# A change to a kernel

A Trainium2 kernel in raw Bass. Each change is traced through the code before it is run; then its result is given, and at the end why.

## The inputs

From the reference program:

~~~python
D_MODEL = 1024
BATCH = 1
SEQ = 256
DEPTH = 2
GRID_W = 64
CTX_LEN = 256
HEAD_DIM = 64
EPS = 1e-6
NEG = -1e30
FOURIER_WIDTH = D_MODEL // 2
FOURIER_GROUPS = 4
FOURIER_GROUP_CH = FOURIER_WIDTH // FOURIER_GROUPS
WIN_Q_HEADS = (D_MODEL // 2) // HEAD_DIM
WIN_KV_HEADS = 2
WIN_RADIUS = 128
WIN_BLOCK = 128
EV_IN_WIDTH = FOURIER_WIDTH + (WIN_Q_HEADS + 2 * WIN_KV_HEADS) * HEAD_DIM
EV_OUT_WIDTH = FOURIER_WIDTH + WIN_Q_HEADS * HEAD_DIM
NA_HEADS = D_MODEL // HEAD_DIM
NA_KH = 8
NA_KW = 16
ROPE_THETA = 10000.0
ROPE_FREQS = HEAD_DIM // 4
D_FF = ((8 * D_MODEL // 3 + 255) // 256) * 256
N_EVEN = (DEPTH + 1) // 2
N_ODD = DEPTH // 2
DEPTH_2 = 1
N_META = 16
D_HY = 512
HY_GROUPS = 8
HY_SHORT = 3
HY_EMB = 33
HY_BANDS = (HY_EMB - 1) // 2
HY_FFN = 64
HY_TARGET = 1e-2
HY_DECAY_HI = 0.3
HY_DECAY_LO = 1.5
D_RG = 1024
RG_HEADS = 8
RG_HEAD_DIM = D_RG // RG_HEADS
RG_CONV = 4
RG_C = 8.0
PEER_HEADS = 8
N_KEYS = 128
N_EXPERTS = N_KEYS * N_KEYS
D_KEY = 256
def setup_inputs(seed=0):
    out = dict(first_inputs(seed))
    for name, value in second_inputs(seed + 1).items():
        if name != "x":
            out[name + "_2"] = value
    return out
def setup_inputs(seed=0):
    import zlib
    import numpy as np
    out = dict(_drawn_inputs(seed))
    spreads = {}
    factors = {'norm1_g': 5.924,
     'norm2_g': 3.662,
     'ev_q_norm': 8.0,
     'ev_k_norm': 8.0,
     'ev_sink': 8.0,
     'od_q_norm': 8.0,
     'od_k_norm': 8.0,
     'od_rel_bias': 8.0,
     'g_final_2': 24.985,
     'b_gate_2': 54.832,
     'hy_freq_2': 37.477,
     'rg_gate_b_2': 200.0,
     'g_ffn_2': 200.0,
     'meta_2': 8.0,
     'g_mix_2': 8.0,
     'hy_conv_b_2': 8.0,
     'hy_w1_2': 2.699,
     'hy_b1_2': 2.699,
     'hy_w2_2': 2.814,
     'hy_b2_2': 3.702,
     'hy_w3_2': 2.704,
     'hy_b3_2': 3.581,
     'rg_conv_b_2': 64.0,
     'rg_gate_w_2': 18.192,
     'rg_lambda_2': 60.672}
    for name, (base, spread) in spreads.items():
        noise = np.random.default_rng([zlib.crc32(name.encode()), seed]).standard_normal(out[name].shape)
        drawn = base * np.exp(spread * noise) if base else spread * noise
        out[name] = __import__('jax').numpy.asarray(drawn.astype(out[name].dtype))
    for name, factor in factors.items():
        out[name] = (out[name] * factor).astype(out[name].dtype)
    return out
~~~

## The kernel

This version passes the check below. Parts that the changes do not touch are left out, as marked.

~~~python
from contextlib import ExitStack
import numpy as np
import concourse.bass as bass
from concourse import mybir
F32 = mybir.dt.float32
F32R = mybir.dt.float32r
U32 = mybir.dt.uint32
ALU = mybir.AluOpType
ACT = mybir.ActivationFunctionType
AX = mybir.AxisListType.X
P = 128
D = 1024
DC = D // P
L = 256
C = 256
T = L + C
QT = L // P
FF = 2816
FC = FF // P
HD = 64
EPS = 1e-6
NEG = -1e30
META = 16
LT = META + L
HY = 512
HC = HY // P
RC = 8
EMB = 33
HF = 64
FQ = 384
TTW = [128, 128, LT - 256]
KEYS = 128
AHEAD = 21
PH = 8
TOPK = 16
RING = 6
# ... lines 37 to 43 stand in the diff
          ("od_in", 24), ("ada1b", 32), ("od_out", 8), ("ffn_gu1", 2 * FC), ("ffn_d1", FC),
          ("w_in2a", 16), ("rg_gate0", 2), ("w_in2b", 12), ("w_in2c", 6), ("rg_gate1", 2), ("w_in2d", 10), ("rg_out", 8),
          ("hy_out", 4), ("w_out2", 8), ("wq", 16), ("peer0", AHEAD), ("peer", 2 * KEYS - AHEAD)]
SLOT = {}
_at = 0
for _n, _c in STREAM:
    SLOT[_n] = _at
    _at += _c
NSLOTS = _at
SPLIT = ("ev_in", "ffn_gu0", "ffn_d0", "od_in", "ffn_gu1", "ffn_d1", "w_in2a", "w_in2b", "w_in2c", "w_in2d", "peer")
ORD = {}
KIND = []
_n = [0, 0]
for _name, _c in STREAM:
    _k = _name in SPLIT
    ORD[_name] = _n[_k]
    for _i in range(_c):
        KIND.append((_k, _n[_k], _name, _i))
        _n[_k] += 1
TILES = [("ev_in", 10), ("ev_out", 8), ("ffn_gu0", 2 * FC), ("ffn_d0", 8), ("od_in", 24), ("od_out", 8),
         ("ffn_gu1", 2 * FC), ("ffn_d1", 8), ("w_in2a", 16), ("rg_gate0", 16), ("w_in2b", 12),
         ("w_in2c", 6), ("rg_gate1", 16), ("w_in2d", 10), ("rg_out", 8), ("hy_out", 8), ("w_out2", 8), ("wq", 16), ("peer0", AHEAD)]
TILE = {}
_at = 0
for _n, _c in TILES:
    TILE[_n] = _at
    _at += _c
PARAMS = [("c", 16), ("ada_b", 96), ("n1g", 16), ("n2g", 16), ("gmix", 8), ("gffn", 8), ("qkg", 4),
          ("sink", 8), ("hcw", 36), ("hcb", 12), ("hskip", 4), ("rcw", 64), ("rcb", 16), ("rgb", 32),
          ("rlam", 16), ("bgate", 16), ("hyb", 4)]
MIX = [(_n, _j) for _n in ("w_in2a", "w_in2b", "w_in2c", "w_in2d") for _j in range(dict(TILES)[_n])]
PAR = {}
_at = 0
for _n, _c in PARAMS:
    PAR[_n] = _at
    _at += _c
NPAR = _at
X0 = 0
H0 = 4096
V10 = 8192
P0 = 12288
SQ0 = 20480
R0 = 26624
SQ10, R10 = 24576, 25600
DFTE0 = 29184
MASKE0 = 30720
BIAS0 = 26624
ATT0 = 34816
COS0 = 40960
SIN0 = 41472
MASKO0 = 41984
SMALL0 = 42496
PR0 = 0
NP0 = 9792
N0 = 11968
RAW0 = 16320
PARTA0, PARTB0, PARTC0 = 30608, 38144, 42496
SQB0 = 14144
XC0, RG0, IG0, TG0, HFW0 = (14144 + 2176 * _i for _i in range(5))
FILT0 = 25024
HID0 = 26448
KF0 = 27536
KS0 = 32768
FCOS0 = 35840
FSIN0 = 36992
ICOS0 = 38144
ISIN0 = 38960
U0 = 14144
VX0 = 17408
UT0 = 18496
UF0 = KS0
YF0 = 0
YT0 = UT0
RGATE0 = 25024
MT0 = 14144
HR0 = 40320
# ... lines 120 to 125 stand in the diff
GF0 = 2048
FS0 = 3072
Q0, S0, S20, TS0, TI0, TIF0 = 0, 6144, 10240, 14336, 14848, 15360
CD0, CD20, CS0, CI0 = 15872, 19968, 24064, 24320
CH0, CL0, CHF0, CLF0, EQ0, EQ20 = 24576, 24832, 25088, 25344, 25600, 27648
E1F0, E2F0, GV0, GM0 = 29696, 29952, 30208, 30464
TAIL0 = 32768
SMALLS = [("ident", 128), ("ones", 128), ("block", 128), ("perm", 128), ("iota", 128), ("iota16", 16),
          ("pick", 12), ("strip", 4)]
SM = {}
_at = 0
for _n, _c in SMALLS:
    SM[_n] = _at
    _at += _c
NSM = _at
PAR0 = SMALL0 + NSM
MOD0 = PAR0 + NPAR
GA0 = MOD0 + 192
CS_0 = GA0 + 64
ST0 = CS_0 + DC * CONDW
RS0 = ST0 + 256
SP0 = RS0 + 512
NSMALL = SP0 + 96 - SMALL0
ATT = [dict(pairs=4, qt=4), dict(pairs=8, qt=2)]
UNITS = 32
PAIRS = UNITS // 2
def ada_strip(k, half):
    return (2 * k + k // 4 % 2) % 4 ^ half
def build(nc, t, out):
    with ExitStack() as ctx:
        small_zone = ctx.enter_context(nc.sbuf_tensor("small_zone", [P, NSMALL], F32))
        ring = ctx.enter_context(nc.sbuf_tensor("weight_ring", [P, RING * 1024], F32))
        with nc.sbuf_tensor("main_zone", [P, TAIL0], F32) as main_zone:
            with nc.sbuf_tensor("tail_zone", [P, SMALL0 - TAIL0], F32) as tail_zone:
                pass
        with nc.sbuf_tensor("residual_place", [P, H0], F32):
            with nc.sbuf_tensor("act_parts", [P, 2 * DC * T], F32R) as act_parts:
                with nc.sbuf_tensor("ffn_hidden_parts", [P, 2 * FC * T], F32R) as ffn_hidden_parts:
                    with nc.sbuf_tensor("first_w_parts", [P, PARTS * 2 * 1024], F32R) as first_w_parts:
                        pass
        with nc.sbuf_tensor("mixer_rows_place", [P, NP0], F32):
# ... lines 167 to 189 left out
        bank = [ctx.enter_context(nc.psum_tensor(f"bank{i}", [P, 512], F32)) for i in range(8)]
        def sem(name):
            return ctx.enter_context(nc.semaphore(name))
        def view(at, *dims, parts=P):
            n = int(np.prod(dims))
            if at >= SMALL0:
                v = small_zone[0:parts, at - SMALL0:at - SMALL0 + n]
            elif at >= TAIL0:
                assert at + n <= SMALL0
                v = tail_zone[0:parts, at - TAIL0:at - TAIL0 + n]
            else:
                assert at + n <= TAIL0
                v = main_zone[0:parts, at:at + n]
            if len(dims) == 2:
                return v.rearrange("p (a b) -> p a b", a=dims[0])
            if len(dims) == 3:
                return v.rearrange("p (a b c) -> p a b c", a=dims[0], b=dims[1])
            if len(dims) == 4:
                return v.rearrange("p (a b c d) -> p a b c d", a=dims[0], b=dims[1], c=dims[2])
            return v
# ... lines 210 to 213 left out
        ident, ones, block64, perm, iota = (small(n) for n in ("ident", "ones", "block", "perm", "iota"))
# ... lines 215 to 270 left out
        act_chain = sem("act_chain")
        dve_chain = sem("dve_chain")
        pool_chain = sem("pool_chain")
        hres_ready = sem("second_residual_ready")
        vx_ready = sem("hyena_product_ready")
        ut_ready = sem("hyena_input_transposed")
        ut_copied = sem("hyena_input_copied")
        hid_ready = sem("filter_hidden_ready")
        hid_arg = sem("filter_argument_ready")
        hid_sin = sem("filter_sine_ready")
        bias_row = sem("filter_bias_row_ready")
        scanned = sem("rg_scanned")
        filt_ready = sem("filter_taps_ready")
        filt_read = sem("filter_taps_read")
        filt_sums = sem("filter_sums_ready")
        dft_ready = sem("dft_ready")
        dft_copied = sem("dft_copied")
        spec_ready = sem("spectrum_ready")
        conv_ready = sem("long_conv_ready")
        hyena_done = sem("hyena_done")
        xc_ready = sem("rg_conv_ready")
        logs_ready = sem("rg_logs_ready")
        decay_ready = sem("rg_decay_ready")
        ratio_ready = sem("rg_ratio_ready")
        mult_ready = sem("rg_mult_ready")
        lam_exp = sem("lambda_exp_ready")
        lam_neg = sem("lambda_neg_ready")
        yr_ready = sem("rg_output_ready")
        merged = sem("merged_ready")
        ks_ready = sem("key_scores_ready")
        ks_copied = sem("key_scores_copied")
        cs_sub = sem("candidate_scores_shifted")
        cs_exp = sem("candidate_scores_exp")
        picks_ready = sem("picks_ready")
        picks_t = sem("picks_transposed")
        picks_copied = sem("picks_copied")
        oh1 = sem("first_one_hot_ready")
        oh2 = sem("second_one_hot_ready")
        keys_staged = sem("first_keys_staged")
        gate_psum = sem("expert_gates_summed")
        gate_copied = sem("expert_gates_copied")
# ... lines 312 to 317 stand in the diff
        parts_begun = sem("expert_blocks_begun")
        w_hi = sem("weight_high_parts")
        w_lo = sem("weight_low_parts")
        a_full = sem("activations_gated")
        a_hi = sem("activation_high_parts")
        eu_ready = sem("expert_products_ready")
        gelu_ready = sem("expert_gelu_ready")
        ea_ready = sem("expert_activations_ready")
        ev_used = sem("expert_activations_used")
        acc_ready = sem("expert_sum_ready")
        ysq_ready = sem("final_squares_ready")
        yvar_ready = sem("final_var_ready")
        ystd_ready = sem("final_std_ready")
        out_ready = sem("out_ready")
        out_done = sem("out_done")
        X = view(X0, DC, T)
        H = view(H0, DC, T)
        HR = view(HR0, DC, LT)
        N2 = view(N20, DC, L)
        raw = view(P0, DC, T)
        gate_act = view(COS0, 2, T)
        TERMS = ((0, 0), (0, 1), (1, 0))
        rstd = view(RS0, T)
        MOD = view(MOD0, 2, 48, 2)
        GA = view(GA0, 2, 2, DC, 2)
        cond = view(CS_0, DC, CONDW)
        ada_cols = [bank[7][:, 0:32], bank[7][:, 0:96], bank[7][:, 0:64]]
        ada_sums = [view(R0 + 1024, 2, 512), view(R0 + 1024, 2, 512), view(SQ10, 2, 512)]
        ADA_BANKS = [(0, 1), (6, 7), (6, 7)]
        PR = view(PR0, 44, LT)
        norms = [
            dict(src=X, n=T, out=H, sq=view(SQ0, DC, T), layer=0, which=0),
            dict(src=X, n=T, out=H, sq=view(SQ0, DC, T), layer=0, which=1),
            dict(src=X, n=T, out=H, sq=view(H0, DC, T), layer=1, which=0),
            dict(src=X[:, :, 0:L], n=L, out=H[:, :, 0:L], sq=view(SQ0, DC, L), layer=1, which=1),
            dict(src=HR, n=LT, out=view(RAW0, DC, LT), sq=view(SQB0, DC, LT), gain="gmix"),
            dict(src=HR[:, :, META:LT], n=L, out=N2, sq=view(SQB0, DC, L), gain="gffn"),
        ]
        BEFORE = {1: "ev_out", 2: "ffn_d0", 3: "od_out", 5: "w_out2"}
        def squared(k, c):
            return sum(DC if j in BEFORE else 1 for j in range(k)) + (c + 1 if k in BEFORE else 1)
# ... lines 359 to 366 left out
        bias = [[view(BIAS0 + (2 * qt + g) * 8 * L, 8, L) for g in range(2)] for qt in range(QT)]
        mask_o = view(MASKO0, QT, L)
        stat = view(ST0, 4, 2 * UNITS)
# ... lines 370 to 386 left out
        def _(sp):
# ... lines 388 to 401 left out
            while s < NSLOTS:
# ... lines 403 to 411 left out
                with sp.Fori(0, run // RING) as i:
                    for j in range(RING):
                        sp.wait_ge(sem_, i * RING + (v + j))
                        src = t["stream"][bass.ds(i * RING + (s + j), 1), :, :].rearrange("a p n -> p (a n)")
                        r = (s + j) % RING
                        sp.dma_start(ring[:, r * 1024:(r + 1) * 1024], src).then_inc(landed[r], 16)
# ... lines 418 to 423 left out
        def _(pe):
            def weights(s, i=None):
                v = 16 * (s // RING + 1)
                pe.wait_ge(landed[s % RING], v if i is None else i * 16 + v)
                return ring[:, (s % RING) * 1024:(s % RING + 1) * 1024].rearrange("p (k m) -> p k m", k=8)
            def bank_of(n, i=None):
                if n >= LB:
                    pe.wait_ge(tile_free, n - LB + 1 if i is None else i * RING + (n - LB + 1))
                return bank[n % LB]
            def project(name, count, rhs, w, start=0, until=None, normed_by=None):
                s0, n0 = SLOT[name], TILE[name]
                def tile(j, i=None):
                    wb = weights(s0 + j, i)
                    o = bank_of(n0 + j, i)
                    for k in range(DC):
                        if j == 0 and normed_by is not None:
# ... lines 440 to 449 left out
                if rounds >= 2:
                    with pe.Fori(0, rounds) as i:
# ... lines 452 to 509 left out
            def project_and_sum(name, rhs, w, k, phase=None):
                for m in range(DC):
                    project(name, DC, rhs, w, m, m + 1)
                    if m == 0 and phase is not None:
# ... lines 514 to 621 left out
            def split_block(n, i=None, parts=None):
                pe.wait_ge(w_lo, n + 1 if i is None else i * RING + (n + 1))
                return (fwp if parts is None else parts)[n % PARTS].rearrange("p h (k m) -> p h k m", k=DC)
# ... lines 625 to 636 left out
            def gate_up(l, w):
                name = f"ffn_gu{l}"
                rounds = 2 * FC // RING
                with pe.Fori(0, rounds) as i:
# ... lines 641 to 713 left out
            def dft(n):
                kind, f = n // 3, n % 3
                src = [ut, ut, ks[:, 0], ks[:, 1]][kind]
# ... lines 717 to 720 left out
                for tt in range(3):
                    mm = pe.matmul(bank[4 + k % 2][:, :], table[0:TTW[tt], tt, f * P:(f + 1) * P],
                                   src[0:TTW[tt], tt, :], start=(tt == 0), stop=(tt == 2))
# ... lines 724 to 800 left out
            packed("hy_out", DC, HC, lambda m, k: yh[:, k, META:LT], L)
            pe.wait_ge(merged, 1)
            project_and_sum("w_out2", MG, L, 5)
            q, kt_ = view(Q0, 16, L), view(KEYT0, 16, KEYS)
            def key_scores(g):
                evacuated(pe, "wq", 4 * g + 4)
                pe.wait_ge(keys_in, 16)
                for tt in range(QT):
                    n = QT * g + tt
                    if n >= 2:
                        pe.wait_ge(ks_copied, n - 1)
                    for j in range(4):
                        mm = pe.matmul(bank[4 + n % 2][:, j * KEYS:(j + 1) * KEYS], q[:, 4 * g + j, tt * P:(tt + 1) * P],
                                       kt_[:, 4 * g + j, :], start=True, stop=True)
                    mm.then_inc(ks_ready, 1)
            for j in range(16):
                project("wq", 16, N2, L, j, j + 1, normed_by=5)
                if j % 4 == 0 and j >= 4:
                    key_scores(j // 4 - 1)
            key_scores(3)
            pe.wait_ge(ks_copied, 8)
            acc = [bank[4 + n] for n in range(4)]
            for n in range(4):
                for j in range(4):
                    c, tt = (n % 2) * 4 + j, n // 2
                    mm = pe.matmul(acc[n][:, j * P:(j + 1) * P], HR[:, c, META + tt * P:META + (tt + 1) * P], ident,
                                   start=(j == 0), stop=False, skip_group_check=True)
            mm.then_inc(seeded, 1)
            project("peer0", AHEAD, N2, L)
            evacuated(pe, "peer0", AHEAD)
            pe.wait_ge(picks_ready, 1)
            for n, at in enumerate((E1F0, E2F0, GV0)):
                for tt in range(QT):
                    mm = pe.transpose(bank[n][:, tt * P:(tt + 1) * P], view(at, QT, P)[:, tt, :], ident)
                mm.then_inc(picks_t, 1)
            pe.wait_ge(picks_copied, 3)
            one1, one2 = view(OH10, 16, P), view(OH20, 16, P)
            def gate_tokens(i=None):
                def at(v, per):
                    return v if i is None else i * per + v
                for g in range(4):
# ... lines 842 to 847 stand in the diff
                    for j in range(4):
                        mm = pe.matmul(bank[g][:, j * P:(j + 1) * P], one1[:, 4 * g + j, :], one2[:, 4 * g + j, :],
                                       start=True, stop=True)
                    mm.then_inc(gate_psum, 1)
            gate_tokens()
            with pe.Fori(1, L // 16) as i:
                gate_tokens(i)
            pe.wait_ge(gate_copied, L // 4)
            pe.wait_ge(n2_split, 1)
            B = ORD["peer"]
            def up(e, b, i=None):
                pe.wait_ge(w_lo, B + b + 1 if i is None else i * RING + (B + b + 1))
                w = wp[(B + b) % PARTS].rearrange("p h (k m) -> p h k m", k=DC)
                for k in range(DC):
                    for n, (hw, hx) in enumerate(TERMS):
                        mm = pe.matmul(bank[e % 3][:, 0:L], w[:, hw, k, :], n2p[:, hx, k, :],
                                       start=(k == 0 and n == 0), stop=(k == DC - 1 and n == 2))
                        if k == 0 and n == 0:
                            mm.then_inc(parts_begun, 1)
                mm.then_inc(eu_ready, 1)
            def spread(e, b, i=None, last=False):
                pe.wait_ge(ea_ready, e + 1 if i is None else i * 3 + (e + 1))
                pe.wait_ge(w_lo, B + b + 1 if i is None else i * RING + (B + b + 1))
                for n in range(4):
                    for m, (ha, hw) in enumerate(TERMS):
                        mm = pe.matmul(acc[n][:, :], ap_[:, e % 3, ha, (n // 2) * P:(n // 2 + 1) * P],
                                       wp[(B + b) % PARTS][:, hw, (n % 2) * 512:(n % 2 + 1) * 512], start=False,
                                       stop=(last and m == 2), skip_group_check=True)
                        if n == 0 and m == 0:
                            mm.then_inc(parts_begun, 1)
                mm.then_inc(acc_ready if last else ev_used, 1)
            for e in range(AHEAD):
                spread(e, e)
            up(AHEAD, AHEAD)
            for e in range(AHEAD, AHEAD + 3):
                up(e + 1, 2 * e + 1 - AHEAD)
                spread(e, 2 * e + 2 - AHEAD)
            with pe.Fori(1, (KEYS - AHEAD) // 3) as i:
                for e in range(AHEAD, AHEAD + 3):
                    up(e + 1, 2 * e + 1 - AHEAD, i)
                    spread(e, 2 * e + 2 - AHEAD, i)
# ... lines 889 to 893 left out
        def _(act):
# ... lines 895 to 899 left out
            def square(k, c):
                evacuated(act, BEFORE[k], c + 1)
                act.activation(norms[k]["sq"][:, c, :], norms[k]["src"][:, c, :], ACT.Square).then_inc(squares_ready, 1)
            def ada_copy(phase):
                act.wait_ge(ada_rows, phase + 1)
                for half in range(2):
                    act.activation(ada_sums[phase][:, half, :], bank[ADA_BANKS[phase][half]][:, :],
                                   ACT.Copy).then_inc(ada_rows_copied, 1)
            def norm(k):
                d = norms[k]
                if k not in BEFORE:
# ... lines 911 to 916 left out
                    act.activation(d["sq"], d["src"], ACT.Square).then_inc(squares_ready, 1)
# ... lines 918 to 928 left out
                for c in range(DC):
                    act.wait_ge(scaled_ready, DC * k + c + 1)
                    if k == 4:
                        act.activation(n0p[:, 0, c, :], d["out"][:, c, :], ACT.Copy).then_inc(fin_hi, 1)
                        continue
                    for a, b, s in halves(d["n"]):
                        shift = MOD[:, d["layer"], 24 * d["which"] + c, s:s + 1]
                        last = act.activation(fin[:, 0, c, a:b], raw[:, c, a:b], ACT.Identity, bias=shift)
# ... lines 937 to 940 left out
            def project_in(l, name, j, first):
# ... lines 942 to 944 left out
                if first <= j < first + QKN[l]:
# ... lines 946 to 948 left out
                    act.activation(view(sq_at, w), b[:, 0:w], ACT.Square).then_inc(qk_squares, 1)
                n = L if l == 1 and j < 8 else T
                act.activation(projections[l][:, j, 0:n], b[:, 0:n], ACT.Copy).then_inc(tile_free, 1)
# ... lines 952 to 958 left out
            def v_copy(l, j):
# ... lines 960 to 963 left out
                act.activation(V[l][:, :, j, :], v_bank(l, j)[:, :].rearrange("p (k n) -> p k n", k=4),
                               ACT.Copy).then_inc(vt_copied, 1)
            def attention(l):
                u0 = l * PAIRS
                us = pairs(l)
                for i in range(PAIRS + 2):
                    if i < PAIRS:
                        n = keys_of(l, us[i][1])
                        for half in range(2):
# ... lines 973 to 975 left out
                            act.activation(e, e, ACT.Exp, bias=stat[:, 1, u:u + 1], accum_out=stat[:, 2, u:u + 1]).then_inc(exp_ready, 1)
                    j = i - 2
                    if 0 <= j < PAIRS:
                        n = keys_of(l, us[j][1]) // P
                        for half in range(2):
# ... lines 981 to 983 left out
                            act.activation(att_pt[:, j % 2, half, 0:n], bank[2 + half][:, 0:n * P].rearrange("p (k n) -> p k n", k=n),
                                           ACT.Copy).then_inc(pt_copied, 1)
            def high(name, b, i=None, parts=None):
                s, n = SLOT[name] + b, ORD[name] + b
                v = 16 * (s // RING + 1)
                act.wait_ge(landed[s % RING], v if i is None else i * 16 + v)
                if n >= PARTS:
                    act.wait_ge(parts_begun, n - PARTS + 2 if i is None else i * RING + (n - PARTS + 2))
                parts = fwp if parts is None else parts
                act.activation(parts[n % PARTS][:, 0, :], ring[:, (s % RING) * 1024:(s % RING + 1) * 1024],
                               ACT.Copy).then_inc(w_hi, 1)
# ... lines 995 to 1033 left out
            for u in range(9):
                if u < 8:
# ... lines 1036 to 1038 left out
                    act.activation(view(SQ0 + 4096 + 512 * (u % 2), 512), bank[4 + u % 2][:, :], ACT.Copy).then_inc(f1_copied, 1)
                if u >= 1:
                    v = u - 1
                    act.wait_ge(f2_ready, v + 1)
                    act.activation(H[:, v // 2, (v % 2) * L:(v % 2 + 1) * L], bank[2 + v % 2][:, 0:L], ACT.Copy).then_inc(f2_copied, 1)
# ... lines 1044 to 1065 left out
            def split2(a, b):
                for j in range(a, b):
                    p = tile(*MIX[j])[:, 0:LT]
                    if j < 8:
                        last = act.activation(PR[:, 12 + j, :], p, ACT.Copy)
                    elif j < 16:
                        last = act.activation(PR[:, 12 + j, :], p, ACT.Gelu_apprx_tanh)
                    elif j < 28:
                        last = act.activation(PR[:, j - 16, :], p, ACT.Copy)
                    else:
                        o = PR[:, j, :] if j < 36 else RGATE[:, j - 36, :]
                        last = act.activation(o, p, ACT.Sigmoid, bias=par("bgate", j - 28))
# ... lines 1078 to 1081 left out
            def gate_tiles(d):
                if d == 1:
                    act.wait_ge(scanned, 1)
                for m in range(16):
                    p = tile(f"rg_gate{d}", m)[:, 0:LT]
                    act.activation([RG, IG][m // 8][:, m % 8, :], p, ACT.Sigmoid,
                                   bias=par("rgb", 16 * d + m)).then_inc(tile_free, 1)
            def decays(d, between):
# ... lines 1090 to 1092 left out
                act.activation(RG, RG, ACT.Exp, scale=-1.0).then_inc(decay_ready, 1)
                act.wait_ge(decay_ready, 2 * d + 1)
                act.activation(XC, RG, ACT.Square).then_inc(decay_ready, 1)
# ... lines 1096 to 1101 left out
            def dft_copy(n):
# ... lines 1103 to 1105 left out
                act.activation([uf, kf][kind // 2][:, kind % 2, f, :], bank[4 + k % 2][:, :], ACT.Copy).then_inc(dft_copied, 1)
# ... lines 1107 to 1129 left out
            for n in range(9, 12):
                dft_copy(n)
            high_mix(40)
            split2(38, 44)
            def ut_copy(tt):
                act.wait_ge(ut_ready, tt + 1)
                act.activation(ut[0:TTW[tt], tt, :], bank[6 + tt % 2][0:TTW[tt], :], ACT.Copy).then_inc(ut_copied, 1)
            for m in range(DC):
                if m == 4:
                    for tt in range(3):
                        ut_copy(tt)
                    for n in range(6):
                        dft_copy(n)
                p = tile("rg_out", m)
                act.activation(MG[:, m, :], p[:, 0:L], ACT.Copy).then_inc(tile_free, 1)
            for c in range(DC):
                square(5, c)
            norm(5)
            q = view(Q0, 16, L)
            act.wait_ge(normed, DC * 6)
            s = view(S0, QT, 4, 512)
            def key_scores(g):
                for tt in range(QT):
                    n = QT * g + tt
                    act.wait_ge(ks_ready, n + 1)
                    act.activation(s[:, tt, g, :], bank[4 + n % 2][:, :], ACT.Copy).then_inc(ks_copied, 1)
            for j in range(16):
                b = tile("wq", j)
                last = act.activation(q[:, j, :], b[:, 0:L], ACT.Copy)
                last.then_inc(tile_free, 1)
                if j % 4 == 0 and j >= 4:
                    key_scores(j // 4 - 1)
            key_scores(3)
            act.activation(n2p[:, 0], N2, ACT.Copy).then_inc(n2_high, 1)
            gates = view(0, KEYS, L)
            for e in range(AHEAD):
                b = tile("peer0", e)
                act.activation(gates[:, e, :], b[:, 0:L], ACT.Gelu_apprx_tanh).then_inc(tile_free, 1)
            act.wait_ge(cs_sub, PH // 2)
            g = view(GV0, QT * PH * TOPK)
            act.activation(g, g, ACT.Exp).then_inc(cs_exp, 1)
# ... lines 1171 to 1182 stand in the diff
                n = e + 1 - AHEAD
                act.wait_ge(eu_ready, n if i is None else i * 3 + n)
                b = bank[e % 3][:, 0:L]
                act.activation(b, b, ACT.Gelu_apprx_tanh).then_inc(gelu_ready, 1)
            for b in range(AHEAD + 1):
                high("peer", b, None, wp)
            for e in range(AHEAD, AHEAD + 3):
                high("peer", 2 * e + 1 - AHEAD, None, wp)
                gelu(e)
                high("peer", 2 * e + 2 - AHEAD, None, wp)
            with act.Fori(1, (KEYS - AHEAD) // 3) as i:
                for e in range(AHEAD, AHEAD + 3):
                    high("peer", 2 * e + 1 - AHEAD, i, wp)
                    gelu(e, i)
                    high("peer", 2 * e + 2 - AHEAD, i, wp)
            for e in range(AHEAD + (KEYS - AHEAD) // 3 * 3, KEYS):
                if e + 1 < KEYS:
                    high("peer", 2 * e + 1 - AHEAD, None, wp)
                gelu(e)
                high("peer", min(2 * e + 2, 2 * KEYS - 1) - AHEAD, None, wp)
            act.wait_ge(acc_ready, 1)
            for n in range(4):
                act.activation(view(FS0, 512), bank[4 + n][:, :], ACT.Square, accum_out=stat[:, 0, n:n + 1]).then_inc(ysq_ready, 1)
                act.wait_ge(ysq_ready, n + 1)
            act.wait_ge(yvar_ready, 1)
            act.activation(stat[:, 1, 0:QT], stat[:, 1, 0:QT], ACT.Sqrt).then_inc(ystd_ready, 1)
        @block.vector
        def _(dve):
            links = [0]
            def link(ins):
                links[0] += 1
                ins.then_inc(dve_chain, 1)
                dve.wait_ge(dve_chain, links[0])
            def ts(o, a, s1, s2, op0, op1=None):
                if op1 is None:
                    return dve.tensor_scalar(o, a, s1, None, op0)
                return dve.tensor_scalar(o, a, s1, s2, op0, op1)
            def stt(o, a, s, b, op0, op1):
                return dve.scalar_tensor_tensor(out=o, in0=a, scalar=s, in1=b, op0=op0, op1=op1)
            def tt_(o, a, b, op):
                return dve.tensor_tensor(o, a, b, op)
            def mods(l, which):
                a, b = [(0, 16), (16, 48)][which]
                phase, at = {(0, 0): (0, 0), (0, 1): (1, 0), (1, 0): (1, 64), (1, 1): (2, 0)}[l, which]
                dve.wait_ge(ada_ready, phase + 1)
                p = ada_cols[phase][:, at:at + 2 * (b - a)].rearrange("p (a b) -> p a b", b=2)
# ... lines 1229 to 1233 left out
            def norm(k):
# ... lines 1235 to 1254 left out
                for c in range(DC):
                    if k >= 4:
                        stt(d["out"][:, c, :], d["src"][:, c, :], par(d["gain"], c), bank[5][:, 0:n],
# ... lines 1258 to 1260 left out
                    else:
                        for a, b, s in halves(n):
                            last = stt(raw[:, c, a:b], d["src"][:, c, a:b], GA[:, d["layer"], d["which"], c, s:s + 1],
# ... lines 1264 to 1304 left out
            def attention(l):
# ... lines 1306 to 1310 left out
                for i in range(PAIRS + 3):
                    if i < PAIRS:
# ... lines 1313 to 1316 left out
                        for half in range(2):
# ... lines 1318 to 1327 left out
                            else:
# ... lines 1329 to 1331 left out
                                last = tt_(s[:, 0:L], b[:, 0:L], bias[qt][pair // 4][:, 2 * (pair % 4) + half, :], ALU.add)
# ... lines 1333 to 1355 left out
            def low(name, b, i=None, parts=None):
                s, n = SLOT[name] + b, ORD[name] + b
                dve.wait_ge(w_hi, n + 1 if i is None else i * RING + (n + 1))
                parts = fwp if parts is None else parts
# ... lines 1360 to 1607 left out
            def top(src, rest, vals, idx, rows):
                for j in rows:
                    last = dve.max(vals(j)[:, 0:8], src(j))
                link(last)
                for j in rows:
                    dve.max_index(idx(j)[:, 0:8], vals(j)[:, 0:8], src(j))
                for j in rows:
                    last = dve.match_replace(rest(j), vals(j)[:, 0:8], src(j), LOWEST)
                link(last)
                for j in rows:
                    last = dve.max(vals(j)[:, 8:16], rest(j))
                link(last)
                for j in rows:
# ... lines 1621 to 1679 left out
            dve.wait_ge(picks_copied, 3)
            dve.wait_ge(seeded, 1)
            one1, one2 = view(OH10, 16, P), view(OH20, 16, P)
            e1, e2, gt = view(E1T0, L), view(E2T0, L), view(GT0, L)
            gates = view(0, KEYS, L)
            def gate_ahead(h, i=None):
                for g in (2 * h, 2 * h + 1):
                    dve.wait_ge(gate_kept, L // 4 - 3 + g if i is None else i * 4 + (g - 3))
                    a = (gates[:, 0:AHEAD, L - 16 + 4 * g:L - 12 + 4 * g] if i is None
                         else gates[:, 0:AHEAD, bass.ds(i * 16 + (4 * g - 16), 4)]).rearrange("p e t -> p t e")
                    tt_(a, bank[g][:, :].rearrange("p (t e) -> p t e", t=4)[:, :, 0:AHEAD], a, ALU.mult).then_inc(gate_copied, 1)
            def rows(i=None):
                def col(v, j, n=1):
                    return v[:, j:j + n] if i is None else v[:, bass.ds(i * 16 + j, n)]
                for g in range(2):
                    if i is not None:
                        dve.wait_ge(gate_psum, i * 4 + (2 * g - 2))
                    tt_(one2[:, 8 * g:8 * g + 8, :], col(e2, 8 * g, 8).unsqueeze(2).broadcast_to([P, 8, P]),
                        iota.unsqueeze(1).broadcast_to([P, 8, P]), ALU.is_equal).then_inc(oh2, 1)
                    for j in range(8 * g, 8 * g + OWN1):
                        ts(one1[:, j, :], iota, col(e1, j), col(gt, j), ALU.is_equal, ALU.mult).then_inc(oh1, 1)
                    if i is not None:
                        gate_ahead(g, i)
            rows()
            with dve.Fori(1, L // 16) as i:
                rows(i)
# ... lines 1706 to 1709 left out
            def gated(e):
                if e >= 3:
                    dve.wait_ge(ev_used, e - 2)
                dve.tensor_copy(ap_[:, e % 3, 0, :], gates[:, e, :]).then_inc(a_hi, 1)
                dve.wait_ge(a_hi, e + 1)
                tt_(ap_[:, e % 3, 1, :], gates[:, e, :], ap_[:, e % 3, 0, :].bitcast(F32), ALU.subtract).then_inc(ea_ready, 1)
            def activate(e, i=None):
                p = bank[e % 3][:, 0:L]
                n = e + 1 - AHEAD
                dve.wait_ge(gelu_ready, n if i is None else i * 3 + n)
                g = gates[:, e, :] if i is None else gates[:, bass.ds(i * 3 + e, 1), :].rearrange("p a t -> p (a t)")
                tt_(p, p, g, ALU.mult).then_inc(a_full, 1)
                dve.wait_ge(a_full, n if i is None else i * 3 + n)
                if i is not None:
# ... lines 1724 to 1727 left out
                dve.wait_ge(a_hi, e + 1 if i is None else i * 3 + (e + 1))
# ... lines 1729 to 1737 left out
            with dve.Fori(1, (KEYS - AHEAD) // 3) as i:
# ... lines 1739 to 1759 left out
        def _(pool):
# ... lines 1761 to 1774 left out
            def attention(l):
                for i, (pair, qt) in enumerate(pairs(l)):
                    for half in range(2):
                        u = 2 * (l * PAIRS + i) + half
                        pool.wait_ge(rsum_ready, u + 1)
                        e = att[:, i % 4, half, 0:keys_of(l, qt)]
                        pool.tensor_scalar(e, e, stat[:, 3, u:u + 1], 1.0, ALU.mult, ALU.mult).then_inc(probs_ready, 1)
            attention(0)
            evacuated(pool, "ffn_d0", DC)
            pool.wait_ge(normed, DC * 3)
            pool.dma_start(view(MASKO0, QT * L), t["mask_odd"][:, :]).then_inc(bias_in, 16)
            for qt in range(QT):
                for qr in range(2):
                    r0 = 3 - (2 * qt + qr)
                    for g in range(2):
                        src = t["rel_bias"][8 * g:8 * g + 8, :, r0 * 64:(r0 + 4) * 64].rearrange("h q k -> q h k")
                        pool.dma_start(bias[qt][g][64 * qr:64 * qr + 64], src).then_inc(bias_in, 16)
            pool.wait_ge(bias_in, 16 * 9)
            for qt in range(QT):
                for g in range(2):
                    last = pool.tensor_tensor(bias[qt][g], bias[qt][g],
                                              mask_o[:, qt, :].unsqueeze(1).broadcast_to([P, 8, L]), ALU.add)
            last.then_inc(bias_masked, 1)
            attention(1)
            evacuated(pool, "ffn_d1", DC)
            pool.dma_start(HR[:, :, 0:META], t["metaT"].rearrange("(c p) n -> p c n", p=P)).then_inc(meta_in, 16)
            pool.wait_ge(x_ready, 1)
            pool.dma_start(view(FCOS0, 3 * FQ), t["dft_cos"][:, :]).then_inc(hyena_in, 16)
            pool.dma_start(view(FSIN0, 3 * FQ), t["dft_sin"][:, :]).then_inc(hyena_in, 16)
            pool.dma_start(view(KF0, 2 * 3 * HY), t["decay"][:, :]).then_inc(hyena_in, 16)
            pool.dma_start(view(FILT0, LT, parts=EMB), t["hyena_z"][:, :]).then_inc(hyena_in, 16)
            pool.dma_start(view(FILT0 + LT, HF, parts=EMB), t["hy_w1"][:, :]).then_inc(hyena_in, 16)
            pool.dma_start(view(FILT0 + LT + HF, HF, parts=HF), t["hy_w2"][:, :]).then_inc(hyena_in, 16)
            pool.dma_start(view(FILT0 + LT + 2 * HF, 2 * HY, parts=HF + 1), t["hy_w3"][:, :]).then_inc(hyena_in, 16)
            pool.wait_ge(tile_ready, TILE["w_in2d"] + 10)
            pool.dma_start(view(ICOS0, 3 * LT), t["idft_cos"][:, :]).then_inc(inverse_in, 16)
            pool.dma_start(view(ISIN0, 3 * LT), t["idft_sin"][:, :]).then_inc(inverse_in, 16)
            pool.wait_ge(hyena_done, 1)
            pool.dma_start(view(KEYT0, 16 * KEYS), t["keysT"][:, :]).then_inc(keys_in, 16)
            pool.wait_ge(n2_high, 1)
            pool.tensor_tensor(n2p[:, 1], N2, n2p[:, 0].bitcast(F32), ALU.subtract).then_inc(n2_split, 1)
# ... lines 1816 to 1846 stand in the diff
def tables():
    f = np.float32
    smalls = np.zeros((P, NSM), f)
    smalls[:, SM["ident"]:SM["ident"] + P] = np.eye(P)
    smalls[:, SM["ones"]:SM["ones"] + P] = 1
    smalls[:, SM["block"]:SM["block"] + P] = np.kron(np.eye(2), np.ones((64, 64)))
    perm = np.zeros((P, P), f)
    for m in range(P):
        if m % 32 < 16:
            perm[m + 16, m] = -1
        else:
            perm[m - 16, m] = 1
    smalls[:, SM["perm"]:SM["perm"] + P] = perm
    smalls[:, SM["iota"]:SM["iota"] + P] = np.arange(P)
    smalls[:, SM["iota16"]:SM["iota16"] + 16] = np.arange(16)
    smalls[::32, SM["strip"]:SM["strip"] + 4] = np.eye(4)
    smalls[:, SM["pick"]:SM["pick"] + 12] = (np.arange(P) % 32)[:, None] == np.arange(12)
    tok = np.arange(L)
    inv = np.power(f(10000.0), -np.arange(16, dtype=f) / f(16)).astype(f)
    ang = np.concatenate([(tok // 64).astype(f)[:, None] * inv, (tok % 64).astype(f)[:, None] * inv], 1)
    cos, sin = np.ones((P, T), f), np.zeros((P, T), f)
    for m in range(P):
        a = ang[:, (m % 64) // 32 * 16 + m % 16].astype(np.float64)
        cos[m, :L], sin[m, :L] = np.cos(a), np.sin(a)
    c = 2 * np.pi * (np.outer(np.arange(P), np.arange(P)) % P) / P
    n = 2 * np.pi * (np.outer(np.arange(L), np.arange(L)) % L) / L
    scale = 1 / np.sqrt(P * L)
    chan = np.concatenate([np.cos(c) * scale, np.sin(c) * scale], 1)
    toks = np.stack([np.cos(n), -np.sin(n)]).reshape(2, 2, P, L).transpose(2, 0, 1, 3).reshape(P, -1)
    dft_even = np.concatenate([chan, toks], 1).astype(f)
    me = np.zeros((L, T), f)
    q, k = np.arange(L)[:, None], np.arange(L)[None]
    me[:, :L] = np.where(np.abs(k - q) <= 128, 0, NEG)
    mask_even = me.reshape(QT, P, T).transpose(1, 0, 2).reshape(P, -1)
    cq = np.arange(64)
    c0 = np.clip(cq - 8, 0, 48)
    ok = (cq[None] >= c0[:, None]) & (cq[None] < c0[:, None] + 16)
    mask_odd = np.tile(np.where(ok, 0, NEG).astype(f), (2, 8))
    nf, N = LT + 1, 2 * LT
    a = 2 * np.pi * (np.outer(np.arange(LT), np.arange(nf)) % N) / N
    def rows(m, n):
# ... lines 1888 to 1901 left out
    return dict(smalls=smalls, rope_cos=cos, rope_sin=sin, dft_even=dft_even, mask_even=mask_even,
                mask_odd=np.ascontiguousarray(mask_odd), dft_cos=rows(np.cos(a), FQ), dft_sin=rows(np.sin(a), FQ),
                idft_cos=rows(((np.cos(a) * wf) / N).T, LT), idft_sin=rows(((np.sin(a) * wf) / N).T, LT),
                decay=np.concatenate([rows(dec, HY), rows(decb, HY)], 1), hyena_z=z.T.astype(f))
# ... lines 1906 to 1912 left out
def layout(x):
# ... lines 1914 to 1930 left out
    gates = packed8(x["rg_gate_w_2"][0].reshape(32, P, P))
    parts["rg_gate0"], parts["rg_gate1"] = gates[:2], gates[2:]
# ... lines 1933 to 1986 left out
~~~

## The check

Each version is built for the chip and then run in the instruction-level simulator with its race detector on. The run must end, and the outputs must be finite and agree with the reference within bounds. A version can fail by a data race, a semaphore race, a deadlock, NaN or inf, wrong values, a read of memory that it has not written, or a refusal by the build. The simulator fills memory that was never written with NaN and refuses most reads of bytes that still belong to an earlier tile.

## Change 1, to the kernel above

~~~diff
--- before.py
+++ after.py
@@ -37,7 +37,8 @@
 PARTS = 3
 LB = 3
 LOWEST = -3.0e38
-OWN1 = 5
+OWN1 = 4
+OWNP = 6
 CONDW = 42
 GROUP = 2
 STREAM = [("ada0a", 16), ("ev_in", 10), ("ada0b", 32), ("ada1a", 16), ("ev_out", 8), ("ffn_gu0", 2 * FC), ("ffn_d0", FC),
@@ -120,6 +121,7 @@
 N20 = 30720
 KEYT0 = 36864
 E1T0, E2T0, GT0 = 38912, 39168, 39424
+NE1T0, NGT0 = 39696, 39952
 OH10 = 36864
 OH20 = 40448
 Y0 = 0
@@ -312,6 +314,9 @@
         fin_hi = sem("input_high_parts")
         seeded = sem("residual_in_sum")
         oh1_pool = sem("first_one_hot_of_gpsimd")
+        oh1_act = sem("first_one_hot_of_scalar")
+        key_distance = sem("key_distance_squared")
+        negated = sem("negated_keys_and_gates")
         n2_high = sem("expert_input_high_parts")
         gate_kept = sem("later_gates_copied")
         n2_split = sem("expert_input_split")
@@ -842,6 +847,7 @@
                     pe.wait_ge(oh1, at(g // 2 * OWN1 + (OWN1 if g % 2 else 4), 2 * OWN1))
                     pe.wait_ge(oh2, at(g // 2 + 1, 2))
                     if g % 2:
+                        pe.wait_ge(oh1_act, at(g // 2 + 1, 2))
                         pe.wait_ge(oh1_pool, at(g // 2 + 1, 2))
                     if i is not None:
                         pe.wait_ge(gate_copied, at(g - 3, 4))
@@ -1171,12 +1177,42 @@
             for n, at in enumerate((E1T0, E2T0, GT0)):
                 act.wait_ge(picks_t, n + 1)
                 act.activation(view(at, L), bank[n][:, 0:L], ACT.Copy).then_inc(picks_copied, 1)
+            act.wait_ge(picks_copied, 3)
+            for src, at in ((E1T0, NE1T0), (GT0, NGT0)):
+                act.activation(view(at, L), view(src, L), ACT.Copy, scale=-1.0).then_inc(negated, 1)
             act.wait_ge(n2_split, 1)
-            with act.Fori(0, L // 16) as i:
-                for g in range(4):
-                    act.wait_ge(gate_psum, i * 4 + (g + 1))
-                    act.activation(gates[:, AHEAD:, bass.ds(i * 16 + 4 * g, 4)].rearrange("p e t -> p t e"),
-                                   bank[g][:, :].rearrange("p (t e) -> p t e", t=4)[:, :, AHEAD:], ACT.Copy).then_inc(gate_kept, 1)
+            act.wait_ge(negated, 2)
+            act.wait_ge(seeded, 1)
+            one1 = view(OH10, 16, P)
+            gt, ne1, ngt = view(GT0, L), view(NE1T0, L), view(NGT0, L)
+            def first_rows(h, i=None):
+                def col(v, j):
+                    return v[:, j:j + 1] if i is None else v[:, bass.ds(i * 16 + j, 1)]
+                if i is not None:
+                    act.wait_ge(gate_psum, i * 4 + (2 * h - 2))
+                rows = one1[:, 8 * h + OWN1:8 * h + OWNP, :]
+                for m in range(OWNP - OWN1):
+                    last = act.activation(rows[:, m, :], iota, ACT.Square, bias=col(ne1, 8 * h + OWN1 + m))
+                last.then_inc(key_distance, 1)
+                act.wait_ge(key_distance, h + 1 if i is None else i * 2 + (h + 1))
+                for m in range(OWNP - OWN1):
+                    j = 8 * h + OWN1 + m
+                    last = act.activation(rows[:, m, :], rows[:, m, :], ACT.Relu, bias=col(gt, j), scale=col(ngt, j))
+                last.then_inc(oh1_act, 1)
+            def gates_out(h, i=None):
+                for g in (2 * h, 2 * h + 1):
+                    act.wait_ge(gate_psum, L // 4 - 3 + g if i is None else i * 4 + (g - 3))
+                    o = gates[:, AHEAD:, L - 16 + 4 * g:L - 12 + 4 * g] if i is None else gates[:, AHEAD:, bass.ds(i * 16 + (4 * g - 16), 4)]
+                    act.activation(o.rearrange("p e t -> p t e"), bank[g][:, :].rearrange("p (t e) -> p t e", t=4)[:, :, AHEAD:],
+                                   ACT.Copy).then_inc(gate_kept, 1)
+            for h in range(2):
+                first_rows(h)
+            with act.Fori(1, L // 16) as i:
+                for h in range(2):
+                    gates_out(h, i)
+                    first_rows(h, i)
+            for h in range(2):
+                gates_out(h)
             act.wait_ge(gate_copied, L // 4)
             s0 = SLOT["peer"]
             def gelu(e, i=None):
@@ -1816,31 +1852,31 @@
             pool.wait_ge(picks_copied, 3)
             pool.wait_ge(seeded, 1)
             one1 = view(OH10, 16, P)
-            staged = view(ST0, 2, 2, 8 - OWN1)
+            staged = view(ST0, 2, 2, 8 - OWNP)
             def stage(slot, j, i=None):
                 for n, at in enumerate((E1T0, GT0)):
                     v = view(at, L + 16)
-                    last = pool.tensor_copy(staged[:, slot, n], v[:, j:j + 8 - OWN1] if i is None
-                                            else v[:, bass.ds(i * 16 + j, 8 - OWN1)])
+                    last = pool.tensor_copy(staged[:, slot, n], v[:, j:j + 8 - OWNP] if i is None
+                                            else v[:, bass.ds(i * 16 + j, 8 - OWNP)])
                 last.then_inc(keys_staged, 1)
             def first_rows(g):
-                for n in range(8 - OWN1):
-                    last = pool.tensor_scalar(one1[:, 8 * g + OWN1 + n, :], iota, staged[:, g, 0, n:n + 1],
+                for n in range(8 - OWNP):
+                    last = pool.tensor_scalar(one1[:, 8 * g + OWNP + n, :], iota, staged[:, g, 0, n:n + 1],
                                               staged[:, g, 1, n:n + 1], ALU.is_equal, ALU.mult)
                 last.then_inc(oh1_pool, 1)
-            stage(0, OWN1)
+            stage(0, OWNP)
             for g in range(2):
                 pool.wait_ge(keys_staged, g + 1)
                 if g:
                     pool.wait_ge(oh1_pool, g)
-                stage(1 - g, 8 * g + 8 + OWN1)
+                stage(1 - g, 8 * g + 8 + OWNP)
                 first_rows(g)
             with pool.Fori(1, L // 16) as i:
                 for g in range(2):
                     pool.wait_ge(gate_psum, i * 4 + (2 * g - 2))
                     pool.wait_ge(keys_staged, i * 2 + (g + 1))
                     pool.wait_ge(oh1_pool, i * 2 + g)
-                    stage(1 - g, 8 * g + 8 + OWN1, i)
+                    stage(1 - g, 8 * g + 8 + OWNP, i)
                     first_rows(g)
             pool.wait_ge(ea_ready, KEYS)
             pool.dma_start(view(GF0, D), t["g_final"].rearrange("(a n) -> a n", a=1).broadcast_to([P, D])).then_inc(gfinal_in, 16)
~~~

### Trace

1. The hunks in order:
 - Constants: `OWN1` goes from 5 to 4, and `OWNP = 6` is new.
 - New tail places: `NE1T0, NGT0 = 39696, 39952`.
 - Three new semaphores: `oh1_act`, `key_distance`, `negated`.
 - PE: odd groups also wait on `oh1_act`.
 - ACT: two negating copies, a `first_rows` that builds rows 4 and 5 of each half of `one1`, and `gates_out` shifted by one trip with a tail. These touch banks 0 to 3, `gates` and `gate_kept`.
 - Pool: stages and builds two rows per half (6, 7) instead of three; `staged` shrinks.

2. Space. `E1T0` fills 38912..39168, `E2T0` up to 39424 and `GT0` up to 39680. `NE1T0` fills 39696..39952 and `NGT0` 39952..40208. `HR0` starts at 40320 and `OH20` at 40448; `OH10` ends at 38912. There is no overlap among live names.
 - Does the 39696 start matter? Pool views `view(at, L + 16)`, so the `GT0` view ends at 39424+272 = 39696, exactly there.
 - Does Pool read unwritten bytes? On the last trip i=15, g=1, it has j = 22 and reads columns 262 and 263, that is 39686 and 39687. `ISIN0` was loaded over 38960..39776, so these bytes were written, and they stay outside `NE1T0`. The values are never used.
 - Older users of 39696..40208: the inverse table ends at 39776 and is read by PE before `hyena_done`. ACT writes the new places after `picks_t`, which PE posts long after. Closed.

3. Row coverage. Half h has rows 8h..8h+7.
 - DVE writes `range(8 * g, 8 * g + OWN1)`, rows 0 to 3.
 - ACT writes `8 * h + OWN1:8 * h + OWNP`, rows 4 and 5.
 - Pool writes `8 * g + OWNP + n` for n in 0, 1, rows 6 and 7.
 All eight are covered once.

4. PE counts. `oh1` at `at(g // 2 * OWN1 + (OWN1 if g % 2 else 4), 2 * OWN1)` gives 4, 4, 8, 8 on trip 0, plus 8 per trip. DVE adds 4 per half and 8 per trip, so the counts match. Even groups use rows 0 to 3 of a half, all DVE's, so they need neither ACT nor Pool. Odd groups wait for `oh1_act` at 1 and 2, plus 2i; ACT adds one per half. On trip 15 the values are 31 and 32, and ACT's total is 2 + 15*2 = 32.

5. ACT before the loop. `picks_copied` reaches 3 before the negating copies, so `E1T0` and `GT0` are complete. Each negation posts `negated`, and `act.wait_ge(negated, 2)` precedes every use. `act.wait_ge(seeded, 1)` follows PE's key score matmuls (their `KEYT0` place becomes `OH10`). PE completes in program order, as the Trainium skill states in its TensorE page, so overwriting the keys is ordered. `n2_split` is posted by Pool before Pool waits on `picks_copied`, so no circle arises there.

6. Square to Relu. Both touch the same rows. Only the second Square posts `key_distance`; the ACT queue is strict FIFO in the Trainium skill, but does the in-place Relu see both rows? The wait is for `h + 1`, then `i * 2 + (h + 1)`: 1, 2 before the loop, 3, 4 at i=1, 31, 32 at i=15. The increment falls on the later Square of one stream, an idiom the kernel also uses with the Pool rows. The producers are one engine only, so no other increment can meet the wait.

7. WAR on `one1`. `first_rows(h, i)` waits `gate_psum` at 4i + 2h - 2. At i=1 the values are 2 and 4; at i=8, 30 and 32; at i=15, 58 and 60. Value 4i-2 means groups 0 and 1 of trip i-1 finished, the only readers of rows 0 to 7; value 4i covers rows 8 to 15. Closed by that line.

8. Gate copies. `gates_out(h, i)` waits 4i + g - 3: at i=1 this is 1, 2, 3, 4, writing columns 16i + 4g - 16 = 0, 4, 8, 12. At i=15 the values are 57..60 with columns 224..236. The tail waits 61..64 with columns 240..252. All 64 groups are written once, and `gate_kept` totals 64.
 - Is there a bank clash? DVE's `gate_ahead` reads bank g only after `gate_kept` reaches 4i + g - 3, that is after ACT's read of that same group. PE rewrites bank g after `gate_copied` 4i + g - 3, posted by DVE's later read. So each bank has PE, ACT, DVE in turn.

9. Deadlock. At trip i=1, PE group 0 needs `oh1` 12, `oh2` 3 and `gate_copied` 1.
 - DVE writes its rows after `gate_psum` 2, then `gate_ahead` needs `gate_kept` 1 and 2.
 - ACT's `gates_out(0, 1)` needs `gate_psum` 1 and 2, both from trip 0. Then ACT's `first_rows(0, 1)` posts `oh1_act` 3, which PE group 1 wants.
 - Half 1 needs `gate_psum` 3 and 4, again trip 0.
 No ACT wait of trip i needs PE work of trip i. Trip 0 needs only rows written before the loops. The last DVE `gate_ahead` calls sit in omitted lines; the None branch of the function expects `L // 4 - 3 + g`, which ACT's tail supplies. No cycle.

10. Pool slots. `stage(0, 6)` takes columns 6, 7; g=0 stages 14, 15 into slot 1; g=1 stages 22, 23 into slot 0, the rows 6, 7 of trip 1. At i=1, g=0, columns 30, 31 go to slot 1. Slot reuse still waits on `oh1_pool`. `keys_staged` counts are unchanged. `staged` is 8 floats in `ST0`.

11. Arithmetic. Square gives d = (key - e1)², an exact integer. Relu then gives max(0, gt - gt*d): gt at d=0, exactly 0 at d=1, and zero for larger d provided gt is not negative. gt comes from `ACT.Exp` of the candidate scores followed by a normalisation in omitted lines; an exponential weighting is positive. The result equals DVE's `is_equal` times gate. No NaN arises, since every column 0..255 of the negated tables is written.

12. Legality. ACT takes bias and scale as per-partition SBUF pointers and computes func(scale*in + bias) by the Trainium skill's ScalarE page. Square, Relu and Copy are ordinary functions. Is `bass.ds` legal in a bias or scale? DVE uses the same register-held column as a pointer scalar; for ACT the Trainium skill does not say, and Pool stages its columns. The same is open for Copy with a scale of -1.0. Both are residual risks, not found faults.

13. Later reuse. ACT reaches `high("peer", ...)` only after `gate_copied` 64, by which time PE has read all one-hots and ACT's own reads of the negated tables have been consumed through `oh1_act`. Whatever the omitted placement of `wp`, that order holds.

14. Weighing. Counts, columns, row ownership and bank turns all agree through first, middle and last trips. The riskiest new access is ACT's rewrite of `one1` rows, closed by `act.wait_ge(gate_psum, i * 4 + (2 * h - 2))`. The remaining doubt is a builder refusal of the register-addressed bias or scale. The forecast is a pass.

Verdict before the run: it passes the check (chance of passing: 83 in 100).

### Result

The version passed the check. It also gave the right result on a Trainium2 chip.

## Why change 1 passed

A near version failed with a data race:

~~~text
PsumBankConflict: PSUM bank conflict (core 0): PE WRITE(bank0) and the earlier Activation READ(bank0) both use PSUM bank 0, partitions 0-31, and nothing orders them: the earlier instruction is Activation instruction #755 and engine PE is only synchronized with Activation instructions through #754.
Prior Instruction I-9340 : ACT Activation out=[dt.float32@tail_zone_set+6928:[[9728, 128], [1, 256]]] in=[dt.float32@bank0_set:[[512, 128], [1, 256]], 0, -1, 0] func=ActivationFunctionType.Copy  update:S[negated_keys_and_gates]++1
[cut]
~~~

From that version to this one:

~~~diff
--- before.py
+++ after.py
@@ -1178,8 +1178,8 @@
                 act.wait_ge(picks_t, n + 1)
                 act.activation(view(at, L), bank[n][:, 0:L], ACT.Copy).then_inc(picks_copied, 1)
-            for n, at in ((0, NE1T0), (2, NGT0)):
-                act.activation(view(at, L), bank[n][:, 0:L], ACT.Copy, scale=-1.0).then_inc(negated, 1)
+            act.wait_ge(picks_copied, 3)
+            for src, at in ((E1T0, NE1T0), (GT0, NGT0)):
+                act.activation(view(at, L), view(src, L), ACT.Copy, scale=-1.0).then_inc(negated, 1)
             act.wait_ge(n2_split, 1)
-            act.wait_ge(picks_copied, 3)
             act.wait_ge(negated, 2)
             act.wait_ge(seeded, 1)
~~~

The weakest place is PE's first write to bank 0 after the transposed picks are copied out. On the unrolled trip, `gate_tokens()` skips `pe.wait_ge(gate_copied, ...)` because `i` is None, and group 0 waits only on DVE's `oh1` and `oh2`. Its protection from ACT's reads of that bank is `pe.wait_ge(picks_copied, 3)`, which covers ACT's instructions only through the last of the three copies that post `picks_copied`.

In the near version the negating copies read `bank[n][:, 0:L]` and posted `negated`, which PE does not wait on. The message names that pair: the PE write of bank 0, and Activation #755, the copy that updates `negated_keys_and_gates`, with PE synchronized only through #754. Bank 2, also read there, was covered: PE group 1 waits on `oh1_act`, which ACT posts after `act.wait_ge(negated, 2)`.

Here the negating copies read `view(src, L)` from `E1T0` and `GT0` in SBUF, so the three copies that post `picks_copied` are ACT's last bank reads before the write. The moved `act.wait_ge(picks_copied, 3)` orders ACT's own writes before these reads.

The rule, from the message and the Trainium skill's PSUM page: two engines' accesses to one bank and quadrant must be ordered. The near version on a chip: not run.

The trace in hindsight. Steps 4 and 7 to 9 carried the forecast; their counts recompute, among them `oh1` 12, `gate_psum` 58 and 60, and 64 gate copies. Step 5 found the wait before the negating copies, but closed only the SBUF dependency. It did not note that reading `view(src, L)` keeps banks 0 and 2 clear. Step 8 covered the bank turns of the later trips and left out trip 0, where the near version fails.

Step 2's list of older users is incomplete. Steps 9 and 11 rest partly on left-out lines. The run settles step 12's doubts for this kernel: register-held bias and scale columns and Copy with `scale=-1.0` build, and gave the right result on a chip.

To carry over. When a change adds another reader of a PSUM bank, check that the next writer waits, directly or through a chain of waits, on a semaphore posted by that reader or by a later compute instruction or drain of its engine, first on the unrolled trip where the loop's usual waits are skipped.
